# A change to a kernel

A Trainium2 kernel in Tile. Each change is traced through the code before it is run; then its result is given, and at the end why.

## The inputs

From the reference program:

~~~python
D_MODEL = 1024
BATCH = 1
SEQ = 1024
DEPTH = 1
N_HEADS = 16
HEAD_DIM = D_MODEL // N_HEADS
D_ATTN = N_HEADS * HEAD_DIM
BLOCK_Q = 128
SB_SCALE = HEAD_DIM ** -0.5
POOL_WINDOWS = (2, 4, 8, 16)
N_POOL_GROUPS = len(POOL_WINDOWS)
D_POOL = D_MODEL
POOL_GROUP_DIM = D_POOL // N_POOL_GROUPS
SPLITS = (D_ATTN, D_ATTN, D_ATTN, D_ATTN, D_POOL, D_POOL, D_MODEL, D_MODEL)
IN_COLS = sum(SPLITS)
EPS = 1e-6
kernel_name = "hybrid_stickbreak_pool_block"
_drawn_inputs = setup_inputs
def setup_inputs(seed: int = 0) -> dict:
    key = jax.random.key(seed)
    ks = jax.random.split(key, 13)
    f32 = jnp.float32
    nrm = lambda k, shape, s: jax.random.normal(k, shape, f32) * s
    return {
        "x": nrm(ks[0], (BATCH, SEQ, D_MODEL), 1.0),
        "c": nrm(ks[1], (BATCH, D_MODEL), 1.0),
        "norm_gain": 1.0 + nrm(ks[2], (DEPTH, D_MODEL), 0.05),
        "w_ada": nrm(ks[3], (DEPTH, D_MODEL, 3 * D_MODEL), 0.5 * D_MODEL ** -0.5),
        "b_ada": nrm(ks[4], (DEPTH, 3 * D_MODEL), 0.01),
        "w_in": nrm(ks[5], (DEPTH, D_MODEL, IN_COLS), D_MODEL ** -0.5),
        "pool_w": nrm(ks[6], (DEPTH, N_POOL_GROUPS, POOL_GROUP_DIM, POOL_GROUP_DIM), POOL_GROUP_DIM ** -0.5),
        "pool_scale": 1.0 + nrm(ks[7], (DEPTH, D_POOL), 0.1),
        "w_branch_a": nrm(ks[8], (DEPTH, D_ATTN, D_MODEL), D_ATTN ** -0.5),
        "w_branch_b": nrm(ks[9], (DEPTH, D_POOL, D_MODEL), D_POOL ** -0.5),
        "w_out": nrm(ks[10], (DEPTH, D_MODEL, D_MODEL), D_MODEL ** -0.5),
        "final_gain": 1.0 + nrm(ks[11], (D_MODEL,), 0.05),
    }
def setup_inputs(seed=0):
    import zlib
    import numpy as np
    out = dict(_drawn_inputs(seed))
    spreads = {}
    factors = {'norm_gain': 5.294, 'b_ada': 8.0, 'pool_scale': 5.329}
    for name, (base, spread) in spreads.items():
        noise = np.random.default_rng([zlib.crc32(name.encode()), seed]).standard_normal(out[name].shape)
        drawn = base * np.exp(spread * noise) if base else spread * noise
        out[name] = __import__('jax').numpy.asarray(drawn.astype(out[name].dtype))
    for name, factor in factors.items():
        out[name] = (out[name] * factor).astype(out[name].dtype)
    return out
~~~

## The kernel

This version passes the check below.

~~~python
from contextlib import ExitStack
from itertools import cycle
import concourse.bass as bass
import concourse.tile as tile
from concourse import mybir
from concourse._compat import with_exitstack
from concourse.masks import make_identity
F32 = mybir.dt.float32
F32R = mybir.dt.float32r
AF = mybir.ActivationFunctionType
ALU = mybir.AluOpType
PSUM = bass.MemoryType.PSUM
P = 128
D = 1024
S = 1024
KB = D // P
NP = 8
QUANTA = (70,) * 8
GATES = (0, 1, 2, 1, 2, 1, 1, 2)
HT_ORDER = ((0, 0), (0, 2), (1, 0), (1, 2), (0, 1), (0, 3), (1, 1), (1, 3))
LEAD = {0: 3, 1: 3, 2: 3, 3: 3}
NBE = 4
SHARE = (7,) * 8
DEPTH = 2
FIRST = (32, 30)
Z_TAGS = ("z",)
BANKS = {"pj": 2, "z": 3, "av": 1, "tr": 2}
NRAW = {1: 2, 2: 1, 3: 2}
NWT = 3
MOVED = (0, 1)
PLAIN = 12
LO_V = (1, 0, 1, 0, 1, 0, 1, 0)
LO_PB = (1, 1, 1, 1, 2, 2, 2, 2)
HD = 64
BUSY = (6, 3, 3, 3, 6, 2, 0, 2)
EPS = 1e-6
WINDOWS = (2, 4, 8, 16)
CQ, CK, CV, CZA, CU, CZB, CMA, CMB = (8 * i for i in range(8))
@with_exitstack
def block_kernel(ctx, tc, a, out):
    nc = tc.nc
    v, act, gp = nc.vector, nc.scalar, nc.gpsimd
    def pool(name, **kw):
        return tc.tile_pool(name=name, bufs=1, reuse_waits="tile", **kw)
    const = ctx.enter_context(pool("const"))
    big = ctx.enter_context(pool("big"))
    wts = ctx.enter_context(pool("wts"))
    dram = ctx.enter_context(tc.tile_pool(name="dram", bufs=1, space=bass.MemoryType.DRAM))
    psp = ctx.enter_context(tc.tile_pool(name="psp", bufs=2, space=PSUM))
    def bank(tag, name):
        return psp.tile([P, 512], F32, tag=tag, bufs=BANKS[tag], name=name)
    ga_d = dram.tile([NP, P, S], F32, name="ga_d")
    sa_d = dram.tile([KB, P, S], F32, name="sa_d")
    g_d = dram.tile([1, D], F32, name="g_d")
    v_d = dram.tile([NP, P, 8, 4 * HD], F32, name="v_d")
    sb_d = dram.tile([KB, P, S], F32, name="sb_d")
    pb_d = dram.tile([KB, P, S], F32, name="pb_d")
    u_d = dram.tile([KB, P, S], F32, name="u_d")
    wl_d = dram.tile([5 * KB, P, D], F32, name="wl_d")
    ident = const.tile([P, P], F32, name="ident")
    make_identity(nc, ident)
    ones = const.tile([P, P], F32, name="ones")
    gp.memset(ones, 1.0)
    mhalf = const.tile([P, 8], F32, name="mhalf")
    gp.memset(mhalf, -0.5)
    vecs = const.tile([P, 40], F32, name="vecs")
    nc.sync.dma_start(vecs, a["vecs"])
    c_v, gain_v, psc_v = vecs[:, 0:8], vecs[:, 8:16], vecs[:, 16:24]
    bada_v = vecs[:, 24:40]
    pinned = [False]
    def order(op):
        def issue(*args, **kw):
            ins = op(*args, **kw)
            if pinned[0]:
                tc.keep_in_program_order(ins)
        return issue
    mm = order(nc.tensor.matmul)
    def transpose(dst, src):
        order(nc.tensor.transpose)(dst, src, ident)
    def split(src, shape, pl, tag, bufs, hi_eng, lo_eng, name):
        hl = pl.tile([shape[0], 2] + list(shape[1:]), F32R, tag=tag, bufs=bufs, name=name)
        hi, lo = hl[:, 0], hl[:, 1]
        copy_to(hi_eng, hi, src)
        lo_eng.tensor_tensor(lo, src, hi.bitcast(F32), op=ALU.subtract)
        return hi, lo
    def copy_to(eng, dst, src):
        if eng is act:
            act.copy(dst, src)
        elif eng is gp:
            gp.tensor_scalar(dst, src, 1.0, 0.0, op0=ALU.mult, op1=ALU.add)
        else:
            v.tensor_copy(dst, src)
    def load_w(src, name, hi_eng, lo_eng):
        raw = raws[-1].tile([P, KB, P], F32, tag="raw", bufs=NRAW[len(raws)], name=name + "_raw")
        nc.sync.dma_start(raw.rearrange("p k c -> p (k c)"), src)
        return split(raw, [P, KB, P], wts, "whl", 2, hi_eng, lo_eng, name)
    tiles = []
    gates = [c + j for j in range(KB) for c in (CMA, CMB)]
    for p in range(NP):
        tiles += [CK + p, CQ + p] + [gates.pop(0) for _ in range(GATES[p])] + [CZA + p]
    tiles += gates
    early_lo = iter(range(PLAIN, len(tiles)))
    def make_lo(pl, n):
        for _ in range(n):
            i = next(early_lo)
            raw = pl.tile([P, D], F32, tag="lraw", bufs=3, name=f"l{i}_raw")
            nc.sync.dma_start(raw, a["w_in"][tiles[i]])
            hi = pl.tile([P, D], F32R, tag="lhi", bufs=1, name=f"l{i}_hi")
            act.copy(hi, raw)
            v.tensor_sub(raw.bitcast(F32R), raw, hi.bitcast(F32))
            nc.sync.dma_start(wl_d[i], raw)
    def load_parts(i, name):
        if i < PLAIN:
            return load_w(a["w_in"][tiles[i]], name, act, gp)
        raw = raws[-1].tile([P, KB, P], F32, tag="raw", bufs=NRAW[len(raws)], name=name + "_raw")
        nc.sync.dma_start(raw.rearrange("p k c -> p (k c)"), a["w_in"][tiles[i]])
        hl = wts.tile([P, 2, KB, P], F32R, tag="whl", bufs=2, name=name)
        nc.sync.dma_start(hl[:, 1].rearrange("p k c -> p (k c)").bitcast(F32), wl_d[i])
        act.copy(hl[:, 0], raw)
        return hl[:, 0], hl[:, 1]
    def mm3(ps, whl, mhl, kbs, mov, first=True, last=True):
        (wh, wl), (mh, ml) = whl, mhl
        n = len(kbs)
        for i, kb in enumerate(kbs):
            for j, (w, m) in enumerate(((wh, mh), (wh, ml), (wl, mh))):
                mm(
                    ps, w[:, kb], mov(m, kb),
                    start=first and i == 0 and j == 0, stop=last and i == n - 1 and j == 2,
                )
    hT = big.tile([P, 2, KB, S], F32R, tag="hm", bufs=1, name="hT")
    h_hi, h_lo = hT[:, 0], hT[:, 1]
    def hmov(sh):
        return lambda m, kb: m[:, kb, sh * 512:sh * 512 + 512]
    def project(ct, name, use, he, le):
        whl = load_w(a["w_in"][ct], name, he, le)
        for sh in range(2):
            ps = bank("pj", f"{name}_{sh}")
            mm3(ps, whl, (h_hi, h_lo), range(KB), hmov(sh))
            use(sh, ps)
    def sigmoid_out(pl, bufs, dst, name):
        def use(sh, ps):
            sg = pl.tile([P, 512], F32, tag="sg", bufs=bufs, name=f"{name}_sg{sh}")
            act.activation(sg, ps, AF.Sigmoid)
            act.dma_start(dst[:, sh * 512:sh * 512 + 512], sg)
        return use
    def copy_out(pl, bufs, dst, name):
        def use(sh, ps):
            sg = pl.tile([P, 512], F32, tag="sg", bufs=bufs, name=f"{name}_sg{sh}")
            act.copy(sg, ps)
            act.dma_start(dst[:, sh * 512:sh * 512 + 512], sg)
        return use
    rest = ExitStack()
    raws = [rest.enter_context(pool("raw"))]
    early = ExitStack()
    first = early.enter_context(pool("first"))
    with pool("init") as init:
        sig = const.tile([P, 8], F32, name="csig")
        act.activation(sig, c_v, AF.Sigmoid)
        sc = const.tile([P, 8], F32, name="csilu")
        v.tensor_mul(sc, c_v, sig)
        affb = const.tile([P, 8], F32, name="affb")
        v.scalar_tensor_tensor(affb, bada_v[:, 8:16], 1.0, gain_v, ALU.add, ALU.mult)
        mod = [init.tile([P, 2], F32, name=f"mod{kb}") for kb in range(KB)]
        xs = [init.tile([P, D], F32, name=f"x{sb}") for sb in range(4)]
        def load(dst, src):
            tc.keep_in_program_order(nc.sync.dma_start(dst, src))
        def load_x(sb):
            if sb in (4, 6):
                pr = init.tile([P, 2, D], F32, tag="wa", bufs=3, name=f"x{sb}")
                xs.extend([pr[:, 0], pr[:, 1]])
            load(xs[sb], a["x"][sb * P:(sb + 1) * P, :])
        def norm_x(sb):
            st = init.tile([P, 4], F32, tag="st", bufs=4, name=f"st{sb}")
            junk = init.tile([P, D], F32, tag="junk", bufs=1, name=f"junk{sb}")
            act.activation(junk, xs[sb], AF.Square, accum_out=st[:, 0:1])
            gp.tensor_scalar(st[:, 1:2], st[:, 0:1], 1.0 / D, EPS, op0=ALU.mult, op1=ALU.add)
            gp.tensor_tensor(st[:, 2:3], st[:, 1:2], mhalf[:, 0:1], op=ALU.pow)
            v.tensor_scalar_mul(xs[sb], xs[sb], st[:, 2:3])
        was = {}
        def load_mod(kb, parts=1):
            was[kb] = init.tile([P, KB, 2 * P], F32, tag="wa", bufs=3, name=f"wa{kb}")
            n = KB // parts
            for i in range(parts):
                load(was[kb][:, i * n:i * n + n].rearrange("p k c -> p (k c)"), a["w_mod"][kb][:, i * n * 2 * P:(i + 1) * n * 2 * P])
        def modulation(kb):
            if kb == KB:
                return
            wa = was.pop(kb)
            acc = init.tile([P, 2 * P], F32, tag="acc", bufs=2, name=f"acc{kb}")
            v.tensor_scalar_mul(acc, wa[:, 0], sc[:, 0:1])
            for k in range(1, KB):
                v.scalar_tensor_tensor(acc, wa[:, k], sc[:, k:k + 1], acc, ALU.mult, ALU.add)
            mps = bank("av", f"mps{kb}")
            for i in range(2):
                mm(mps[:, i:i + 1], acc[:, i * P:(i + 1) * P], ones[:, 0:1], start=True, stop=True)
            order(act.activation)(mod[kb][:, 0:1], mps[:, 0:1], AF.Identity, bias=bada_v[:, kb:kb + 1])
            order(act.activation)(mod[kb][:, 1:2], mps[:, 1:2], AF.Identity, bias=affb[:, kb:kb + 1], scale=gain_v[:, kb:kb + 1])
        def busy(n, mov=ident):
            for _ in range(n):
                mm(accs[NA - 1][:, :P], ones, mov, start=True, stop=True)
        xts = {}
        def turn_x(sh, kb):
            pt = xts[sh, kb] = bank("tr", f"xt{sh}_{kb}")
            for i in range(4):
                transpose(pt[:, i * P:(i + 1) * P], xs[4 * sh + i][:, kb * P:(kb + 1) * P])
                if (sh, kb) == (0, 0) and i < 3:
                    busy(BUSY[1 + i])
        def make_h(sh, kb, lo_eng):
            hf = init.tile([P, 512], F32, tag="hf", bufs=3, name=f"hf{sh}_{kb}")
            order(act.activation)(hf, xts.pop((sh, kb)), AF.Identity, bias=mod[kb][:, 0:1], scale=mod[kb][:, 1:2])
            sl = slice(sh * 512, sh * 512 + 512)
            order(act.copy)(h_hi[:, kb, sl], hf)
            lo_eng.tensor_sub(h_lo[:, kb, sl], hf, h_hi[:, kb, sl].bitcast(F32))
        NA = 6
        tags = ("pj", "pj", "z", "z", "z", "tr")
        def first_w(i):
            raw = raws[-1].tile([P, KB, P], F32, tag="raw", bufs=NRAW[len(raws)], name=f"wu{i}_raw")
            load(raw.rearrange("p k c -> p (k c)"), a["w_in"][CU + i])
            pl, tag, n = (first, "whl0", NA) if i < NA else (wts, "whl", 2)
            hl = pl.tile([P, 2, KB, P], F32R, tag=tag, bufs=n, name=f"wu{i}")
            order(act.copy)(hl[:, 0], raw)
            gp.tensor_sub(hl[:, 1], raw, hl[:, 0].bitcast(F32))
            return hl[:, 0], hl[:, 1]
        use = [copy_out(first, 3, u_d[i], f"u{i}") for i in range(KB)]
        load_mod(0, 2)
        for sb in range(4):
            load_x(sb)
            norm_x(sb)
        whl, accs = [], [bank(t, f"ua{i}") for i, t in enumerate(tags)]
        h = (h_hi, h_lo)
        pinned[0] = True
        for kb in range(KB + 1):
            kp, sl = kb - 1, slice(0, 512)
            for kind in ("wm" if kb == 0 else "mw"):
                if kind == "m" and kb + 1 < KB:
                    load_mod(kb + 1)
                if kind == "w" and kb < NA:
                    whl.append(first_w(kb))
            todo = [(i, k) for i in range(min(kb, NA)) for k in range(0 if i == kp else kp, kb)]
            for n, (i, k) in enumerate(todo):
                if n == 1:
                    modulation(kb)
                    if kb == 2:
                        busy(BUSY[6])
                mm(accs[i], whl[i][0][:, k], h_hi[:, k, sl], start=k == 0, stop=False)
                mm(accs[i], whl[i][1][:, k], h_hi[:, k, sl], start=False, stop=False)
            if len(todo) < 2:
                if kb < 2:
                    busy(BUSY[4 * kb], was[0][:, 0, :P] if kb == 0 else ident)
                modulation(kb)
            for i, k in todo:
                mm(accs[i], whl[i][0][:, k], h_lo[:, k, sl], start=False, stop=k == KB - 1)
            if kb < KB:
                if kb == 0:
                    turn_x(0, 0)
                make_h(0, kb, gp)
                if kb + 1 < KB:
                    turn_x(0, kb + 1)
                if kb < 2:
                    busy(BUSY[5 + 2 * kb])
        pinned[0] = False
        for i in range(NA, KB):
            whl.append(first_w(i))
        for sb in range(4, 8):
            load_x(sb)
        for i in range(NA):
            use[i](0, accs[i])
        for sb in range(4, 8):
            norm_x(sb)
        for i in range(NA, KB):
            ps = bank("pj", f"u{i}_0")
            mm3(ps, whl[i], h, range(KB), hmov(0))
            use[i](0, ps)
        for kb in range(KB):
            turn_x(1, kb)
            make_h(1, kb, v)
    with pool("vp") as vp:
        def load_wv(hf, k2):
            raw = raws[-1].tile([P, 2, 512], F32, tag="raw", bufs=NRAW[len(raws)], name=f"wv{hf}_{k2}_raw")
            nc.sync.dma_start(raw.rearrange("p k c -> p (k c)"), a["w_v"][hf, k2])
            return split(raw, [P, 2, 512], vp, "wv", 6, act, v, f"wv{hf}_{k2}")
        wv = [[load_wv(0, k2) for k2 in range(4)]]
        for i in reversed(range(KB)):
            ps = bank("pj", f"u{i}_1")
            mm3(ps, whl[i], h, range(KB), hmov(1))
            use[i](1, ps)
            make_lo(vp, 1)
        for hf in range(2):
            if hf == 0:
                wv.append([load_wv(1, k2) for k2 in range(4)])
            for sb in range(8):
                ss = slice(sb * P, (sb + 1) * P)
                ps = bank("pj", f"v{sb}_{hf}")
                for kb in range(KB):
                    hh, hl = h_hi[:, kb, ss], h_lo[:, kb, ss]
                    wh, wl = (w[:, kb % 2] for w in wv[hf][kb // 2])
                    for n, (l, w) in enumerate(((hh, wh), (hh, wl), (hl, wh))):
                        mm(ps, l, w, start=kb == 0 and n == 0, stop=kb == KB - 1 and n == 2)
                vo = vp.tile([P, 8, 2, HD], F32R, tag="vo", bufs=3, name=f"vo{sb}_{hf}")
                pv = ps.rearrange("p (h d) -> p h d", d=HD)
                act.copy(vo[:, :, 0], pv)
                v.tensor_sub(vo[:, :, 1], pv, vo[:, :, 0].bitcast(F32))
                nc.sync.dma_start(
                    v_d[4 * hf:4 * hf + 4, :, sb].rearrange("n p c -> p n c"),
                    vo.rearrange("p (n h) i d -> p n (h i d)", h=2).bitcast(F32),
                )
                make_lo(vp, LO_V[sb])
    early.close()
    with pool("pb") as pb:
        invn = pb.tile([P, 16], F32, name="invn")
        for j in range(16):
            gp.memset(invn[:, j:j + 1], 1.0 / (16 - j))
        gb = pb.tile([P, 2, KB, S], F32R, name="gb")
        for g, win in enumerate(WINDOWS):
            dhl = []
            for cb in range(2):
                j = 2 * g + cb
                u = pb.tile([P, S + 16], F32, tag="u", bufs=2, name=f"u{j}")
                v.memset(u[:, S:], 0.0)
                nc.sync.dma_start(u[:, :S], u_d[j])
                cur, n, step = u, S + 16, 1
                while step < win:
                    nxt = pb.tile([P, S + 16], F32, tag="win", bufs=2, name=f"win{j}_{step}")
                    n -= step
                    v.tensor_add(nxt[:, :n], cur[:, :n], cur[:, step:step + n])
                    cur, step = nxt, 2 * step
                t0 = S - win + 1
                d = pb.tile([P, S], F32, tag="win", bufs=2, name=f"d{j}")
                v.scalar_tensor_tensor(d[:, :t0], cur[:, :t0], 1.0 / win, u[:, :t0], ALU.mult, ALU.subtract)
                tl = pb.tile([P, 16], F32, tag="tl", bufs=2, name=f"tl{j}")
                v.tensor_mul(tl[:, :win - 1], cur[:, t0:S], invn[:, 16 - win + 1:])
                v.tensor_sub(d[:, t0:], tl[:, :win - 1], u[:, t0:S])
                dhl.append(split(d, [P, S], pb, "dhl", 3, v, v, f"dhl{j}"))
            praw = raws[-1].tile([P, 2, 256], F32, tag="raw", bufs=NRAW[len(raws)], name=f"praw{g}")
            nc.sync.dma_start(praw, a["pool_w"][g].rearrange("(k p) d -> p k d", p=P))
            ph, pl_ = split(praw, [P, 2, 256], pb, "phl", 1, v, v, f"phl{g}")
            for ob in range(2):
                j = 2 * g + ob
                zs = [pb.tile([P, 512], F32, tag="zs", bufs=3, name=f"zs{j}_{sh}") for sh in range(2)]
                def silu(sh, ps):
                    act.activation(zs[sh], ps, AF.Sigmoid)
                    v.tensor_mul(zs[sh], ps, zs[sh])
                project(CZB + j, f"wzb{j}", silu, v, gp)
                for sh in range(2):
                    sl = slice(sh * 512, sh * 512 + 512)
                    ps = bank("tr", f"pool{j}_{sh}")
                    for cb in range(2):
                        (dh, dl) = dhl[cb]
                        oc = slice(ob * P, ob * P + P)
                        for i, (w, m) in enumerate(((ph, dh), (ph, dl), (pl_, dh))):
                            mm(ps, w[:, cb, oc], m[:, sl], start=cb == 0 and i == 0, stop=cb == 1 and i == 2)
                    z = zs[sh]
                    v.scalar_tensor_tensor(z, ps, psc_v[:, j:j + 1], z, ALU.mult, ALU.mult)
                    act.copy(gb[:, 0, j, sl], z)
                    v.tensor_sub(gb[:, 1, j, sl], z, gb[:, 0, j, sl].bitcast(F32))
        gacc, bg = (pb.tile([P, S + 16], F32, tag="u", bufs=2, name=n)[:, :D] for n in ("gacc", "bg"))
        nc.sync.dma_start(bg, a["b_gate"].broadcast_to([P, D]))
        for j in range(KB):
            sm = [pb.tile([P, 512], F32, tag="zs", bufs=3, name=f"sm{j}_{sh}") for sh in range(2)]
            whl = load_w(a["w_branch_b"][j], f"wb{j}", v, gp)
            wg = raws[-1].tile([P, D], F32, tag="raw", bufs=NRAW[len(raws)], name=f"wg{j}")
            nc.sync.dma_start(wg, a["w_gate"][j * P:(j + 1) * P, :])
            if j == 0:
                v.tensor_scalar_mul(gacc, wg, sc[:, 0:1])
            else:
                v.scalar_tensor_tensor(gacc, wg, sc[:, j:j + 1], gacc, ALU.mult, ALU.add)
            for sh in range(2):
                ps = bank("pj", f"pb{j}_{sh}")
                mm3(ps, whl, (gb[:, 0], gb[:, 1]), range(KB), hmov(sh))
                act.copy(sm[sh], ps)
                nc.sync.dma_start(pb_d[j][:, sh * 512:sh * 512 + 512], sm[sh])
            make_lo(pb, LO_PB[j])
        for hf in range(2):
            sl = slice(hf * 512, hf * 512 + 512)
            ps = bank("z", f"gate{hf}")
            mm(ps, ones, gacc[:, sl], start=True, stop=True)
            v.tensor_add(bg[:, sl], ps, bg[:, sl])
        nc.sync.dma_start(g_d, bg[0:1, :])
    first_ws = {i: load_parts(i, f"w{tiles[i]}_{i}") for i in range(2)}
    rest.close()
    with pool("at") as at:
        raws.append(at)
        pair = {}
        klz = [at.tile([P, 2, S], F32R, name=f"kl{i}") for i in range(2)]
        for t_ in klz:
            for h in range(2):
                gp.memset(t_[64 * (1 - h):64 * (1 - h) + 64, h].bitcast(F32), 0.0)
        def pair_tiles(p, use):
            def tile_(tag, shape, dt=F32R):
                return at.tile([P] + shape, dt, tag=tag, bufs=2, name=f"{tag}_{p}")
            if use is use_k:
                pair[p] = dict(kh=tile_("kh", [2, S]), kl=klz[p % 2])
            elif use is use_q:
                pair[p]["q"] = [tile_(f"q{h}", [S]) for h in range(2)]
            elif use is use_za:
                pair[p].update(vv=tile_("vv", [8, 2, 2, HD]), za=tile_("za", [S], F32))
        def half(h):
            return slice(64 * h, 64 * h + 64)
        def use_q(p, sh, ps):
            qs, sl = pair[p]["q"], slice(sh * 512, sh * 512 + 512)
            for h in range(2):
                r, o = half(h), half(1 - h)
                act.copy(qs[h][r, sl], ps[r])
                v.tensor_sub(qs[h][o, sl], ps[r], qs[h][r, sl].bitcast(F32))
        def use_k(p, sh, ps):
            kh, kl, sl = pair[p]["kh"], pair[p]["kl"], slice(sh * 512, sh * 512 + 512)
            for h in range(2):
                r, o = half(h), half(1 - h)
                act.copy(kh[r, h, sl], ps[r])
                v.tensor_sub(kl[r, h, sl], ps[r], kh[r, h, sl].bitcast(F32))
                act.dma_start(kh[o, h, sl].bitcast(F32), kh[r, h, sl].bitcast(F32))
        def load_v(p):
            nc.sync.dma_start(pair[p]["vv"].rearrange("p b h i d -> p (b h i d)").bitcast(F32), v_d[p].rearrange("p b c -> p (b c)"))
        def use_za(p, sh, ps):
            z = pair[p]["za"][:, sh * 512:sh * 512 + 512]
            act.activation(z, ps, AF.Sigmoid)
            v.tensor_mul(z, ps, z)
        def projections():
            todo = []
            gates = [(c + j, j, d_) for j in range(KB) for c, d_ in ((CMA, sa_d), (CMB, sb_d))]
            for p in range(NP):
                todo += [(CK + p, p, use_k), (CQ + p, p, use_q)]
                todo += [gates.pop(0) for _ in range(GATES[p])]
                todo.append((CZA + p, p, use_za))
            todo += gates
            ws = first_ws
            def load(i):
                if i < len(todo) and i not in ws:
                    ct = todo[i][0]
                    assert ct == tiles[i]
                    ws[i] = load_parts(i, f"w{ct}_{i}")
            for i, (ct, p, use) in enumerate(todo):
                load(i)
                load(i + 1)
                pair_tiles(p, use)
                if use is use_za:
                    load_v(p)
                gate = use not in (use_k, use_q, use_za)
                if gate:
                    out_ = sigmoid_out(wts, 1, use[p], f"m{ct}")
                for sh in range(2):
                    ps = bank("pj", f"p{ct}_{sh}")
                    for kb in range(KB):
                        wh, wl = ws[i]
                        for n, (w, m) in enumerate(((wh, h_hi), (wh, h_lo), (wl, h_hi))):
                            mm(ps, w[:, kb], m[:, kb, sh * 512:sh * 512 + 512], start=kb == 0 and n == 0, stop=kb == KB - 1 and n == 2)
                        if kb < KB - 1:
                            yield (ct, sh, kb)
                    if gate:
                        out_(sh, ps)
                    else:
                        use(p, sh, ps)
                    yield (ct, sh, KB - 1)
                del ws[i]
        unit_rows = {}
        z_tags = cycle(Z_TAGS)
        def z_items(u):
            p, h, t = u
            st = pair[p]
            rows = unit_rows[u] = []
            if t in MOVED:
                nr = 32 * (15 - 4 * t)
                turned = at.tile([P, 4, 480], F32, tag="turned", bufs=1, name=f"turned{p}_{h}_{t}")
            for qb in (2 * t, 2 * t + 1):
                n0 = qb * P
                W = S - n0
                om = at.tile([P, S], F32, tag="om", bufs=2, name=f"om{p}_{h}_{qb}")
                if t in MOVED:
                    be = at.tile([P, S], F32, tag="be0", bufs=2, name=f"be{p}_{h}_{qb}")
                else:
                    be = at.tile([P, S - 512], F32, tag="be", bufs=NBE, name=f"be{p}_{h}_{qb}")
                nch = (W + 511) // 512
                b0 = 0
                for i in range(nch):
                    n = -(-((W - b0) // P) // (nch - i)) * P
                    zp = bank(next(z_tags), f"z{p}_{h}_{qb}_{i}")
                    ks, qsl = slice(n0 + b0, n0 + b0 + n), slice(n0, n0 + P)
                    mm(zp[:, :n], st["q"][h][:, qsl], st["kh"][:, h, ks], start=True, stop=False)
                    mm(zp[:, :n], st["q"][h][:, qsl], st["kl"][:, h, ks], start=False, stop=True)
                    act.activation(om[:, b0:b0 + n], zp[:, :n], AF.Sigmoid, scale=-0.125)
                    act.activation(be[:, b0:b0 + n], zp[:, :n], AF.Sigmoid, scale=0.125)
                    b0 += n
                    if i == 0:
                        for tl, fill in ((om, 1.0), (be, 0.0)):
                            gp.affine_select(out=tl[:, :P], in_=tl[:, :P], pattern=[[1, P]], compare_op=ALU.is_gt, fill=fill, base=0, channel_multiplier=-1)
                    if i == nch - 1:
                        v.tensor_tensor_scan(om[:, :W], om[:, :W], om[:, :W], 1.0, ALU.mult, ALU.min)
                        v.tensor_mul(be[:, 1:W], be[:, 1:W], om[:, :W - 1])
                        if t in MOVED:
                            b1 = qb - 2 * t
                            dst = turned[:, :, :nr].rearrange("p j (b c) -> p b j c", c=32)[:, b1::2]
                            v.transpose(dst, be[:, :W].rearrange("p (b j c) -> p b j c", j=4, c=32))
                        else:
                            rows.append(be)
                    yield
            if t in MOVED:
                wm = at.tile([P, 4, 480], F32, tag="moved", bufs=2, name=f"moved{p}_{h}_{t}")
                for i in range(4):
                    for j in range(4):
                        nc.sync.dma_start(wm[32 * j:32 * j + 32, i, :nr], turned[32 * i:32 * i + 32, j, :nr])
                rows.append(wm)
        def take(u, kp):
            p, h, t = u
            off, n = (0, 96) if kp == t else (96 + 128 * (kp - t - 1), 128)
            wm = unit_rows[u][0]
            wt = at.tile([P, 2, 4, 128], F32R, tag="wt", bufs=NWT, name=f"wt{p}_{h}_{t}_{kp}")
            act.copy(wt[:, 0, :, :n], wm[:, :, off:off + n])
            v.tensor_sub(wt[:, 1, :, :n], wm[:, :, off:off + n], wt[:, 0, :, :n].bitcast(F32))
            return wt, [(2 * t + 1, 32, 64), (2 * t, 0, 32)] if kp == t else [(2 * kp, 0, 64), (2 * kp + 1, 64, 64)]
        def turn(u, kp):
            p, h, t = u
            if t in MOVED:
                return take(u, kp)
            rows, k0 = unit_rows[u], 2 * t
            pt = bank("tr", f"wt{p}_{h}_{t}_{kp}")
            blocks, off = [], 0
            for kb in (2 * kp, 2 * kp + 1):
                qn = min(2, kb - k0 + 1)
                for i in range(qn):
                    col = (kb - k0 - i) * P
                    transpose(pt[:, off + i * P:off + (i + 1) * P], rows[i][:, col:col + P])
                blocks.append((kb, off, qn * P))
                off += qn * P
            wt = at.tile([P, 2, 512], F32R, tag="wt", bufs=NWT, name=f"wt{p}_{h}_{t}_{kp}")
            act.copy(wt[:, 0, :off], pt[:, :off])
            v.tensor_sub(wt[:, 1, :off], pt[:, :off], wt[:, 0, :off].bitcast(F32))
            return wt, blocks if kp > t else blocks[::-1]
        def product(u, kp, wt, blocks):
            p, h, t = u
            vv = pair[p]["vv"]
            if kp == t:
                i = units.index(u) % 2
                avs[u] = av_bank[:, 256 * i:256 * i + 256]
            for j, (kb, o, n) in enumerate(blocks):
                for i in range(2):
                    if t in MOVED:
                        b0 = 2 - n // 32
                        dst = avs[u].rearrange("p (b i c) -> p i b c", b=2, c=32)[:, :, b0:]
                        mov = wt[:, i, :, o:o + n].rearrange("p i (b c) -> p i b c", c=32)
                    else:
                        dst, mov = avs[u][:, :n], wt[:, i, o:o + n]
                    mm(
                        dst, vv[:, kb, h].rearrange("p a d -> p (a d)"), mov,
                        start=kp == t and j == 0 and i == 0, stop=kp == 3 and j == 1 and i == 1,
                    )
        def finish(u):
            p, h, t = u
            del unit_rows[u]
            av, r = avs.pop(u), half(h)
            if h == 0:
                both[t] = at.tile([P, 256], F32, tag="tp", bufs=3, name=f"tp{p}_{t}")
            tp = both[t]
            act.copy(tp[r], av[64:128])
            v.tensor_add(tp[r], av[0:64], tp[r])
            if h == 1:
                n = 128 if t in MOVED else 256
                for c0 in range(0, 256, n):
                    c1 = t * 256 + (256 - n - c0)
                    gp.tensor_mul(tp[:, c0:c0 + n], tp[:, c0:c0 + n], pair[p]["za"][:, c1:c1 + n])
                    nc.sync.dma_start(ga_d[p][:, c1:c1 + n], tp[:, c0:c0 + n])
            if (h, t) == HT_ORDER[-1]:
                del pair[p]
        avs = {}
        av_bank = bank("av", "avs")
        both = {}
        units = [(p, h, t) for p in range(NP) for h, t in HT_ORDER]
        ahead = {}
        for i, u in enumerate(units):
            ahead.setdefault(i - LEAD[u[2]], []).append(u)
        proj = projections()
        def fill(n):
            for _ in range(n):
                if next(proj, None) is None:
                    return
        def n_z(u):
            return 4 if u[2] < 2 else 2
        chunks = [(u, kp) for u in units for kp in range(u[2], 4)]
        turned_ = []
        def turn_next():
            c = len(turned_)
            if c < len(chunks):
                turned_.append(turn(*chunks[c]))
        def av_items(u):
            c = chunks.index((u, u[2]))
            for kp in range(u[2], 4):
                turn_next()
                yield
                product(u, kp, *turned_[c])
                turned_[c] = None
                c += 1
                if kp == 3:
                    finish(u)
                yield
        def first_items():
            for _ in range(DEPTH):
                turn_next()
                yield
        def step(zus, i, quanta):
            gens = [(z_items(zu), n_z(zu)) for zu in zus]
            if i == -1:
                gens.append((first_items(), DEPTH))
            if i >= 0:
                gens.append((av_items(units[i]), 2 * (4 - units[i][2])))
            order = sorted(((k + 0.5) / n, j) for j, (g, n) in enumerate(gens) for k in range(n))
            done = 0
            for k, (_, j) in enumerate(order):
                next(gens[j][0])
                upto = quanta * (k + 1) // len(order)
                fill(upto - done)
                done = upto
            for g, _ in gens:
                assert next(g, None) is None
        fill(FIRST[0])
        pinned[0] = True
        early_ = sorted(s_ for s_ in ahead if s_ < 0)
        for n, s_ in enumerate(early_):
            step(ahead[s_], s_, FIRST[1] * (n + 1) // len(early_) - FIRST[1] * n // len(early_))
        for p in range(NP):
            used = 0
            for k in range(8):
                upto = QUANTA[p] * sum(SHARE[:k + 1]) // sum(SHARE)
                step(ahead.get(p * 8 + k, []), p * 8 + k, upto - used)
                used = upto
        pinned[0] = False
    with pool("fin") as fin:
        raws.append(fin)
        NK = 20
        def k4(shape, name, dt=F32):
            return fin.tile(shape, dt, tag="k4", bufs=NK, name=name)
        def load_ga(sh):
            ga = []
            for p in range(NP):
                r_ = fin.tile([P, 512], F32, tag="gr", bufs=3, name=f"gr{sh}_{p}")
                nc.sync.dma_start(r_, ga_d[p][:, sh * 512:sh * 512 + 512])
                g_ = k4([P, 2, 512], f"ga{sh}_{p}", F32R)
                act.copy(g_[:, 0], r_)
                v.tensor_sub(g_[:, 1], r_, g_[:, 0].bitcast(F32))
                ga.append(g_)
            return ga
        def load_wo(kb):
            wr = fin.tile([P, D], F32, tag="wor", bufs=2, name=f"wor{kb}")
            nc.sync.dma_start(wr, a["w_out"][kb * P:(kb + 1) * P, :])
            act.copy(wo[:, 0, kb], wr)
            gp.tensor_sub(wo[:, 1, kb], wr, wo[:, 0, kb].bitcast(F32))
        ga = load_ga(0)
        fill(10000)
        bg = fin.tile([P, D], F32, name="bg")
        nc.sync.dma_start(bg, g_d.broadcast_to([P, D]))
        fg = fin.tile([P, D], F32, name="fg")
        nc.sync.dma_start(fg, a["final_gain"].broadcast_to([P, D]))
        wo = big.tile([P, 2, KB, D], F32R, tag="hm", bufs=1, name="wo")
        for sh in range(2):
            sl = slice(sh * 512, sh * 512 + 512)
            ms = []
            for j in range(KB):
                whl = load_w(a["w_branch_a"][j], f"wa{sh}_{j}", act, v)
                s_ = fin.tile([P, 512], F32, tag="s_", bufs=2, name=f"s{sh}_{j}")
                nc.sync.dma_start(s_, sa_d[j][:, sl])
                m_ = fin.tile([P, 512], F32, tag="m_", bufs=2, name=f"m{sh}_{j}")
                nc.sync.dma_start(m_, sb_d[j][:, sl])
                b_ = fin.tile([P, 512], F32, tag="b_", bufs=2, name=f"b{sh}_{j}")
                nc.sync.dma_start(b_, pb_d[j][:, sl])
                v.tensor_mul(m_, m_, b_)
                ps = bank("pj", f"pa{sh}_{j}")
                n = 0
                for p in range(NP):
                    for w, m in ((whl[0], ga[p][:, 0]), (whl[0], ga[p][:, 1]), (whl[1], ga[p][:, 0])):
                        mm(ps, w[:, p], m, start=n == 0, stop=n == 23)
                        n += 1
                v.tensor_mul(s_, ps, s_)
                v.tensor_add(m_, m_, s_)
                ms.append(split(m_, [P, 512], fin, "k4", NK, v, v, f"mhl{sh}_{j}"))
                if sh == 0:
                    load_wo(j)
            if sh == 0:
                ga = load_ga(1)
            for i in range(4):
                sb = 4 * sh + i
                ss = slice(i * P, (i + 1) * P)
                y = fin.tile([P, D], F32, tag="y", bufs=2, name=f"y{sb}")
                nc.sync.dma_start(y, a["x"][sb * P:(sb + 1) * P, :])
                q = fin.tile([P, 8], F32, tag="qq", bufs=2, name=f"qq{sb}")
                edges = (0, 512, 768, 1024) if sb == 7 else (0, 512, 1024)
                pieces = [slice(b0, b1) for b0, b1 in zip(edges, edges[1:])]
                for c_, cl in enumerate(pieces):
                    w_ = cl.stop - cl.start
                    ps = bank(("z", "tr")[c_ % 2], f"o{sb}_{c_}")[:, :w_]
                    n = 0
                    for kb in range(KB):
                        mh, ml = ms[kb][0][:, ss], ms[kb][1][:, ss]
                        for l, w in ((mh, wo[:, 0, kb, cl]), (mh, wo[:, 1, kb, cl]), (ml, wo[:, 0, kb, cl])):
                            mm(ps, l, w, start=n == 0, stop=n == 23)
                            n += 1
                    t_ = fin.tile([P, 512], F32, tag="t_", bufs=2, name=f"t{sb}_{c_}")[:, :w_]
                    v.tensor_mul(t_, ps, bg[:, cl])
                    v.tensor_add(y[:, cl], y[:, cl], t_)
                    act.activation(t_, y[:, cl], AF.Square, accum_out=q[:, c_:c_ + 1])
                    if c_ == 0:
                        gp.tensor_scalar(q[:, 3:4], q[:, 0:1], 1.0 / D, EPS, op0=ALU.mult, op1=ALU.add)
                    else:
                        v.scalar_tensor_tensor(q[:, 3 + c_:4 + c_], q[:, c_:c_ + 1], 1.0 / D, q[:, 2 + c_:3 + c_], ALU.mult, ALU.add)
                    if sb == 7:
                        (gp if c_ == 0 else v).tensor_mul(y[:, cl], y[:, cl], fg[:, cl])
                gp.tensor_tensor(q[:, 7:8], q[:, 2 + len(pieces):3 + len(pieces)], mhalf[:, 0:1], op=ALU.pow)
                for hf in range(2):
                    cl = slice(hf * 512, hf * 512 + 512)
                    o_ = out[sb * P:(sb + 1) * P, cl]
                    if sb < 7:
                        v.scalar_tensor_tensor(y[:, cl], y[:, cl], q[:, 7:8], fg[:, cl], ALU.mult, ALU.mult)
                        nc.sync.dma_start(o_, y[:, cl])
                    elif hf == 0:
                        act.mul(y[:, cl], y[:, cl], q[:, 7:8])
                        act.dma_start(o_, y[:, cl])
                    else:
                        v.tensor_scalar_mul(y[:, cl], y[:, cl], q[:, 7:8])
                        nc.sync.dma_start(o_, y[:, cl])
def kernel(x, c, norm_gain, w_ada, b_ada, w_in, pool_w, pool_scale,
           w_branch_a, w_branch_b, w_out, final_gain):
    import numpy as np
    import concourse.bacc as bacc
    from concourse.bass_utils import run_bass_kernel_spmd
    def cols(t):
        return np.asarray(t).reshape(-1, P).T
    def col_tiles(w):
        w = np.asarray(w)
        k, n = w.shape
        t = w.reshape(k // P, P, n // P, P).transpose(2, 1, 0, 3)
        return np.ascontiguousarray(t).reshape(n // P, P, k)
    b = np.asarray(b_ada)[0]
    wm = np.asarray(w_ada)[0]
    w_mod = wm[:, :2 * D].reshape(KB, P, 2, KB, P).transpose(3, 1, 0, 2, 4)
    b_mod = cols(b[:2 * D])
    w_v = np.asarray(w_in)[0][:, 2 * D:3 * D].reshape(4, 2, P, 2, 512).transpose(3, 0, 2, 1, 4)
    arrays = {
        "x": np.ascontiguousarray(np.asarray(x)[0, ::-1]),
        "vecs": np.ascontiguousarray(np.concatenate(
            [cols(np.asarray(c)[0]), cols(np.asarray(norm_gain)[0]), cols(np.asarray(pool_scale)[0]), b_mod], axis=1)),
        "b_gate": np.ascontiguousarray(b[2 * D:][None]),
        "final_gain": np.ascontiguousarray(np.asarray(final_gain)[None]),
        "w_mod": np.ascontiguousarray(w_mod).reshape(KB, P, 2 * D),
        "w_gate": np.ascontiguousarray(wm[:, 2 * D:]),
        "w_in": col_tiles(np.asarray(w_in)[0]),
        "w_v": np.ascontiguousarray(w_v).reshape(2, 4, P, D),
        "pool_w": np.ascontiguousarray(np.asarray(pool_w)[0]),
        "w_branch_a": col_tiles(np.asarray(w_branch_a)[0]),
        "w_branch_b": col_tiles(np.asarray(w_branch_b)[0]),
        "w_out": np.ascontiguousarray(np.asarray(w_out)[0]),
    }
    nc = bacc.Bacc("TRN2", target_bir_lowering=False, num_devices=1, dynamic_dma_scratch_size=2048)
    aps = {k: nc.dram_tensor(f"in_{k}", t.shape, F32, kind="ExternalInput").ap() for k, t in arrays.items()}
    out = nc.dram_tensor("out_y", (S, D), F32, kind="ExternalOutput").ap()
    with tile.TileContext(nc, schedule_with_timeline_sim=True) as tc:
        block_kernel(tc, aps, out)
    r = run_bass_kernel_spmd(nc, [{f"in_{k}": t for k, t in arrays.items()}], core_ids=[0])
    y = np.asarray(r.results[0]["out_y"])
    return np.ascontiguousarray(y[::-1])[None]
~~~

## The check

Each version is built for the chip and then run in the instruction-level simulator with its race detector on. The run must end, and the outputs must be finite and agree with the reference within bounds. A version can fail by a data race, a semaphore race, a deadlock, NaN or inf, wrong values, a read of memory that it has not written, or a refusal by the build. The simulator fills memory that was never written with NaN and refuses most reads of bytes that still belong to an earlier tile. Tile gives a tile its slot at its first write; tiles of one tag take their slots in the order in which the code first writes them, while other ready work may be reordered; a deadlock over slots is found when the kernel is built.

## Change 1, to the kernel above

~~~diff
--- before.py
+++ after.py
@@ -19,18 +19,16 @@
 GATES = (0, 1, 2, 1, 2, 1, 1, 2)
 HT_ORDER = ((0, 0), (0, 2), (1, 0), (1, 2), (0, 1), (0, 3), (1, 1), (1, 3))
 LEAD = {0: 3, 1: 3, 2: 3, 3: 3}
-NBE = 4
+NBE = (4, 4)
 SHARE = (7,) * 8
 DEPTH = 2
 FIRST = (32, 30)
 Z_TAGS = ("z",)
 BANKS = {"pj": 2, "z": 3, "av": 1, "tr": 2}
-NRAW = {1: 2, 2: 1, 3: 2}
-NWT = 3
-MOVED = (0, 1)
-PLAIN = 12
-LO_V = (1, 0, 1, 0, 1, 0, 1, 0)
-LO_PB = (1, 1, 1, 1, 2, 2, 2, 2)
+NWT = 4
+PLAIN = 8
+LO_V = (1, 1, 1, 1, 1, 1, 1, 0)
+LO_PB = (1, 1, 1, 1, 1, 1, 2, 2)
 HD = 64
 BUSY = (6, 3, 3, 3, 6, 2, 0, 2)
 EPS = 1e-6
@@ -91,7 +89,7 @@
         else:
             v.tensor_copy(dst, src)
     def load_w(src, name, hi_eng, lo_eng):
-        raw = raws[-1].tile([P, KB, P], F32, tag="raw", bufs=NRAW[len(raws)], name=name + "_raw")
+        raw = wts.tile([P, KB, P], F32, tag="raw", bufs=2, name=name + "_raw")
         nc.sync.dma_start(raw.rearrange("p k c -> p (k c)"), src)
         return split(raw, [P, KB, P], wts, "whl", 2, hi_eng, lo_eng, name)
     tiles = []
@@ -112,7 +110,7 @@
     def load_parts(i, name):
         if i < PLAIN:
             return load_w(a["w_in"][tiles[i]], name, act, gp)
-        raw = raws[-1].tile([P, KB, P], F32, tag="raw", bufs=NRAW[len(raws)], name=name + "_raw")
+        raw = wts.tile([P, KB, P], F32, tag="raw", bufs=2, name=name + "_raw")
         nc.sync.dma_start(raw.rearrange("p k c -> p (k c)"), a["w_in"][tiles[i]])
         hl = wts.tile([P, 2, KB, P], F32R, tag="whl", bufs=2, name=name)
         nc.sync.dma_start(hl[:, 1].rearrange("p k c -> p (k c)").bitcast(F32), wl_d[i])
@@ -149,8 +147,6 @@
             act.copy(sg, ps)
             act.dma_start(dst[:, sh * 512:sh * 512 + 512], sg)
         return use
-    rest = ExitStack()
-    raws = [rest.enter_context(pool("raw"))]
     early = ExitStack()
     first = early.enter_context(pool("first"))
     with pool("init") as init:
@@ -214,7 +210,7 @@
         NA = 6
         tags = ("pj", "pj", "z", "z", "z", "tr")
         def first_w(i):
-            raw = raws[-1].tile([P, KB, P], F32, tag="raw", bufs=NRAW[len(raws)], name=f"wu{i}_raw")
+            raw = wts.tile([P, KB, P], F32, tag="raw", bufs=2, name=f"wu{i}_raw")
             load(raw.rearrange("p k c -> p (k c)"), a["w_in"][CU + i])
             pl, tag, n = (first, "whl0", NA) if i < NA else (wts, "whl", 2)
             hl = pl.tile([P, 2, KB, P], F32R, tag=tag, bufs=n, name=f"wu{i}")
@@ -276,7 +272,7 @@
             make_h(1, kb, v)
     with pool("vp") as vp:
         def load_wv(hf, k2):
-            raw = raws[-1].tile([P, 2, 512], F32, tag="raw", bufs=NRAW[len(raws)], name=f"wv{hf}_{k2}_raw")
+            raw = wts.tile([P, 2, 512], F32, tag="raw", bufs=2, name=f"wv{hf}_{k2}_raw")
             nc.sync.dma_start(raw.rearrange("p k c -> p (k c)"), a["w_v"][hf, k2])
             return split(raw, [P, 2, 512], vp, "wv", 6, act, v, f"wv{hf}_{k2}")
         wv = [[load_wv(0, k2) for k2 in range(4)]]
@@ -331,7 +327,7 @@
                 v.tensor_mul(tl[:, :win - 1], cur[:, t0:S], invn[:, 16 - win + 1:])
                 v.tensor_sub(d[:, t0:], tl[:, :win - 1], u[:, t0:S])
                 dhl.append(split(d, [P, S], pb, "dhl", 3, v, v, f"dhl{j}"))
-            praw = raws[-1].tile([P, 2, 256], F32, tag="raw", bufs=NRAW[len(raws)], name=f"praw{g}")
+            praw = wts.tile([P, 2, 256], F32, tag="raw", bufs=2, name=f"praw{g}")
             nc.sync.dma_start(praw, a["pool_w"][g].rearrange("(k p) d -> p k d", p=P))
             ph, pl_ = split(praw, [P, 2, 256], pb, "phl", 1, v, v, f"phl{g}")
             for ob in range(2):
@@ -358,7 +354,7 @@
         for j in range(KB):
             sm = [pb.tile([P, 512], F32, tag="zs", bufs=3, name=f"sm{j}_{sh}") for sh in range(2)]
             whl = load_w(a["w_branch_b"][j], f"wb{j}", v, gp)
-            wg = raws[-1].tile([P, D], F32, tag="raw", bufs=NRAW[len(raws)], name=f"wg{j}")
+            wg = wts.tile([P, D], F32, tag="raw", bufs=2, name=f"wg{j}")
             nc.sync.dma_start(wg, a["w_gate"][j * P:(j + 1) * P, :])
             if j == 0:
                 v.tensor_scalar_mul(gacc, wg, sc[:, 0:1])
@@ -376,10 +372,7 @@
             mm(ps, ones, gacc[:, sl], start=True, stop=True)
             v.tensor_add(bg[:, sl], ps, bg[:, sl])
         nc.sync.dma_start(g_d, bg[0:1, :])
-    first_ws = {i: load_parts(i, f"w{tiles[i]}_{i}") for i in range(2)}
-    rest.close()
     with pool("at") as at:
-        raws.append(at)
         pair = {}
         klz = [at.tile([P, 2, S], F32R, name=f"kl{i}") for i in range(2)]
         for t_ in klz:
@@ -423,7 +416,7 @@
                 todo += [gates.pop(0) for _ in range(GATES[p])]
                 todo.append((CZA + p, p, use_za))
             todo += gates
-            ws = first_ws
+            ws = {}
             def load(i):
                 if i < len(todo) and i not in ws:
                     ct = todo[i][0]
@@ -458,17 +451,12 @@
             p, h, t = u
             st = pair[p]
             rows = unit_rows[u] = []
-            if t in MOVED:
-                nr = 32 * (15 - 4 * t)
-                turned = at.tile([P, 4, 480], F32, tag="turned", bufs=1, name=f"turned{p}_{h}_{t}")
             for qb in (2 * t, 2 * t + 1):
                 n0 = qb * P
                 W = S - n0
                 om = at.tile([P, S], F32, tag="om", bufs=2, name=f"om{p}_{h}_{qb}")
-                if t in MOVED:
-                    be = at.tile([P, S], F32, tag="be0", bufs=2, name=f"be{p}_{h}_{qb}")
-                else:
-                    be = at.tile([P, S - 512], F32, tag="be", bufs=NBE, name=f"be{p}_{h}_{qb}")
+                g = t // 2
+                be = at.tile([P, S - 512 * g], F32, tag=f"be{g}", bufs=NBE[g], name=f"be{p}_{h}_{qb}")
                 nch = (W + 511) // 512
                 b0 = 0
                 for i in range(nch):
@@ -486,31 +474,10 @@
                     if i == nch - 1:
                         v.tensor_tensor_scan(om[:, :W], om[:, :W], om[:, :W], 1.0, ALU.mult, ALU.min)
                         v.tensor_mul(be[:, 1:W], be[:, 1:W], om[:, :W - 1])
-                        if t in MOVED:
-                            b1 = qb - 2 * t
-                            dst = turned[:, :, :nr].rearrange("p j (b c) -> p b j c", c=32)[:, b1::2]
-                            v.transpose(dst, be[:, :W].rearrange("p (b j c) -> p b j c", j=4, c=32))
-                        else:
-                            rows.append(be)
+                        rows.append(be)
                     yield
-            if t in MOVED:
-                wm = at.tile([P, 4, 480], F32, tag="moved", bufs=2, name=f"moved{p}_{h}_{t}")
-                for i in range(4):
-                    for j in range(4):
-                        nc.sync.dma_start(wm[32 * j:32 * j + 32, i, :nr], turned[32 * i:32 * i + 32, j, :nr])
-                rows.append(wm)
-        def take(u, kp):
-            p, h, t = u
-            off, n = (0, 96) if kp == t else (96 + 128 * (kp - t - 1), 128)
-            wm = unit_rows[u][0]
-            wt = at.tile([P, 2, 4, 128], F32R, tag="wt", bufs=NWT, name=f"wt{p}_{h}_{t}_{kp}")
-            act.copy(wt[:, 0, :, :n], wm[:, :, off:off + n])
-            v.tensor_sub(wt[:, 1, :, :n], wm[:, :, off:off + n], wt[:, 0, :, :n].bitcast(F32))
-            return wt, [(2 * t + 1, 32, 64), (2 * t, 0, 32)] if kp == t else [(2 * kp, 0, 64), (2 * kp + 1, 64, 64)]
         def turn(u, kp):
             p, h, t = u
-            if t in MOVED:
-                return take(u, kp)
             rows, k0 = unit_rows[u], 2 * t
             pt = bank("tr", f"wt{p}_{h}_{t}_{kp}")
             blocks, off = [], 0
@@ -533,14 +500,8 @@
                 avs[u] = av_bank[:, 256 * i:256 * i + 256]
             for j, (kb, o, n) in enumerate(blocks):
                 for i in range(2):
-                    if t in MOVED:
-                        b0 = 2 - n // 32
-                        dst = avs[u].rearrange("p (b i c) -> p i b c", b=2, c=32)[:, :, b0:]
-                        mov = wt[:, i, :, o:o + n].rearrange("p i (b c) -> p i b c", c=32)
-                    else:
-                        dst, mov = avs[u][:, :n], wt[:, i, o:o + n]
                     mm(
-                        dst, vv[:, kb, h].rearrange("p a d -> p (a d)"), mov,
+                        avs[u][:, :n], vv[:, kb, h].rearrange("p a d -> p (a d)"), wt[:, i, o:o + n],
                         start=kp == t and j == 0 and i == 0, stop=kp == 3 and j == 1 and i == 1,
                     )
         def finish(u):
@@ -553,11 +514,9 @@
             act.copy(tp[r], av[64:128])
             v.tensor_add(tp[r], av[0:64], tp[r])
             if h == 1:
-                n = 128 if t in MOVED else 256
-                for c0 in range(0, 256, n):
-                    c1 = t * 256 + (256 - n - c0)
-                    gp.tensor_mul(tp[:, c0:c0 + n], tp[:, c0:c0 + n], pair[p]["za"][:, c1:c1 + n])
-                    nc.sync.dma_start(ga_d[p][:, c1:c1 + n], tp[:, c0:c0 + n])
+                sl = slice(t * 256, t * 256 + 256)
+                gp.tensor_mul(tp, tp, pair[p]["za"][:, sl])
+                nc.sync.dma_start(ga_d[p][:, sl], tp)
             if (h, t) == HT_ORDER[-1]:
                 del pair[p]
         avs = {}
@@ -623,15 +582,14 @@
                 used = upto
         pinned[0] = False
     with pool("fin") as fin:
-        raws.append(fin)
         NK = 20
         def k4(shape, name, dt=F32):
             return fin.tile(shape, dt, tag="k4", bufs=NK, name=name)
         def load_ga(sh):
             ga = []
             for p in range(NP):
-                r_ = fin.tile([P, 512], F32, tag="gr", bufs=3, name=f"gr{sh}_{p}")
-                nc.sync.dma_start(r_, ga_d[p][:, sh * 512:sh * 512 + 512])
+                r_ = wts.tile([P, 512], F32, tag="gr", bufs=3, name=f"gr{sh}_{p}")
+                (act if sh == 0 else nc.sync).dma_start(r_, ga_d[p][:, sh * 512:sh * 512 + 512])
                 g_ = k4([P, 2, 512], f"ga{sh}_{p}", F32R)
                 act.copy(g_[:, 0], r_)
                 v.tensor_sub(g_[:, 1], r_, g_[:, 0].bitcast(F32))
@@ -641,7 +599,7 @@
             wr = fin.tile([P, D], F32, tag="wor", bufs=2, name=f"wor{kb}")
             nc.sync.dma_start(wr, a["w_out"][kb * P:(kb + 1) * P, :])
             act.copy(wo[:, 0, kb], wr)
-            gp.tensor_sub(wo[:, 1, kb], wr, wo[:, 0, kb].bitcast(F32))
+            v.tensor_sub(wo[:, 1, kb], wr, wo[:, 0, kb].bitcast(F32))
         ga = load_ga(0)
         fill(10000)
         bg = fin.tile([P, D], F32, name="bg")
~~~

### Trace

1. The diff, in order.
- Constants: NBE becomes (4, 4), NRAW and MOVED go, NWT 3→4, PLAIN 12→8, LO_V and LO_PB change.
- `load_w`, `load_parts`, `first_w`, `load_wv`, `praw`, `wg`: tag "raw" moves from the `raws` pools into `wts`, bufs 2.
- The `rest` pool, `raws` and `first_ws` go; `ws = {}`.
- `z_items`: `turned`, `moved`, the DVE transpose and the 16 DMAs per unit go; `be` gets tags be0 and be1.
- `take` goes; `turn` handles every t through bank "tr".
- `product`: one form of destination. `finish`: one multiply and one store of 256 columns.
- `load_ga`: "gr" moves to `wts`, and the sh 0 load is issued by act. `load_wo`: low part on DVE.

2. Do the low parts still cover every tile? `tiles` has 8·3 + 16 = 40 entries. PLAIN = 8 leaves indices 8..39, 32 rows. `make_lo(vp, 1)` runs 8 times, LO_V sums to 7 and runs for two hf (14), LO_PB sums to 10. 8+14+10 = 32: `next(early_lo)` never runs dry, and `wl_d[39]` is written before `load_parts(39)` reads it. Tiles 0..7 go through `load_w`.

3. `raw`: is every fill the same shape in bytes? [P,8,128], [P,2,512] and [P,D] are 4096 bytes; `praw` is 2048. Each has its DMA write before its copy and subtract, and those end its use. Two slots replace two before `at` and one inside it, so no wait is added. With `ws = {}`, trip 0 calls `load(0)` and `load(1)`, trip i adds i+1, and `del ws[i]` follows; two `whl` slots serve two live entries. The pinned matmuls of tile i precede those of i+1, so the fill of i+2 waits only for earlier PE work.

4. `be` widths: t=0 and 1 give g=0, 1024 columns, W up to 1024. t=2 and 3 give g=1, 512 columns, W = 512, 384, 256, 128. No access exceeds its tile.

5. Can `be` run out of slots? HT_ORDER alternates t in {0,1} and {2,3}. Unit 0 is written at step -3, unit 2 at -1, unit 4 at step 1. At step 1 be0 holds unit 2's two rows, and unit 0's rows were last transposed in step 0, so unit 4 takes those slots. Unit 3 at step 0 joins unit 1 in be1, and unit 5 at step 2 follows unit 1's turns in step 1. In the middle, unit 34 at step 31 needs unit 30 turned by step 30. At the end, unit 63 is written at step 60, after unit 59. Each wait points to transposes earlier in the pinned PE order. No cycle.

6. Does a turn run before its rows exist? Step -1 turns chunks 0 and 1, both of unit 0. Later turns run two chunks ahead; a t=3 unit has one chunk, so its turn reaches the following unit, whose rows were made at least two steps before. Turned but unused `wt` tiles number at most three, against NWT = 4. Each "tr" bank is released by the copy and the subtract of its turn.

7. The indices of `turn` for t=0. kp=0: kb 0 gives qn=1, column 0 of rows[0]; kb 1 gives qn=2, columns 128 of rows[0] and 0 of rows[1]; off = 384. kp=3: kb 7 gives rows[0][896:1024] and rows[1][768:896], inside W = 1024 and 896; off = 512, one bank. For t=1, kb 7 gives rows[0][640:768] and rows[1][512:640], again their last columns. Source, identity and destination are float32 throughout.

8. Accumulation. At kp==t the blocks come reversed, so kb=2t+1 with n=256 carries start and covers every column, and kb=2t with n=128 adds. The Trainium skill's PSUM page says a first_mm clears bits over the whole bank in the quadrants written. The two 256-column halves share a bank, but `av_items` finishes one unit's matmuls before the next unit's start, in pinned PE order, so no open group loses its bits. The reader's data is left alone by that clear.

9. Column order. `rows[i]` is query block 2t+i and lands in columns i·128, so `slice(t * 256, t * 256 + 256)` matches `za` and `ga_d`. The old swap belonged to the moved layout, which goes with it. `gp.tensor_mul` has SBUF operands only, written by both halves h.

10. Removed waits: the DMAs into `moved` and the reads of `turned` had no other consumer. The replacement chain is scan, multiply, transpose, copy, each a tracked tile access. `rows.append(be)` occurs after the multiply.

11. Space in `at`, bytes per partition. Before: const 1312, hm 65536, wts 16384+2048; at: kl, kh, q, vv 65536, za 8192, om 8192, be0 8192, be 8192, turned 7680, moved 15360, wt 12288, tp 3072, raw 4096. That is 226080. After: wts gains raw 8192 and gr 6144; at is 65536+8192+8192+16384+8192+16384+3072 = 125952; total 225568, below the passing figure.

12. Space in `vp` and `pb`. vp: first 55296, wv 49152, lraw 12288, lhi 4096, vo 12288. Without gr the total is 226592, as before; pb likewise stays 227040. If gr's 6144 were reserved from the opening of `wts`, they would be 232736 and 233184, above 229376 − 2048 = 227328. Are they? Every gr tile is first written in `fin`, after vp, pb and at have closed, and a slot is given at first write. On that rule gr does not count here. How the pool reserves an unused tag is not printed; this remains the thin point. fin totals 99616+122944 = 222560.

13. `load_ga(0)` on act: reads of `ga_d` follow the stores through the tracked DRAM tile. `act.copy` of r_ follows its DMA by tile dependency. The stores need only earlier work: the products and the `za` projections. `wor` low parts on DVE have two SBUF inputs that start at partition 0, same quadrant.

14. Weighing: counts, slots, columns and bits all close. The riskiest new access is the transpose of be0 rows for t=0 and 1, closed by the four slots of step 5 and the column sums of step 7. The remaining risk is a build refusal for space, if an unused tag of `wts` is reserved early. The forecast is a pass.

Verdict before the run: it passes the check (chance of passing: 72 in 100).

### Result

The version was refused by the build.

~~~text
ValueError: Not enough space for pool "vp" with 76 kb per partition, max_allocated=0 in MemoryType.SB. There was 70.5625 kb per partition left
  Pool allocated at kernel.py:273
  line 711, in kernel: block_kernel(tc, aps, out)
~~~

## Trying a fix

Step 12 holds this fault as its thin point, and step 14 repeats it: `wts` counts the 6144 bytes of "gr" from the start, so "vp", 76 kb, meets 70.5625 kb. The shortfall is 5568 bytes. `pb` would meet it too; only moving "gr" out of `wts` clears both.

~~~diff
--- before.py
+++ after.py
@@ -589,5 +589,5 @@
             ga = []
             for p in range(NP):
-                r_ = wts.tile([P, 512], F32, tag="gr", bufs=3, name=f"gr{sh}_{p}")
+                r_ = fin.tile([P, 512], F32, tag="gr", bufs=3, name=f"gr{sh}_{p}")
                 (act if sh == 0 else nc.sync).dma_start(r_, ga_d[p][:, sh * 512:sh * 512 + 512])
                 g_ = k4([P, 2, 512], f"ga{sh}_{p}", F32R)
~~~

Without "gr" in `wts`, 6144 bytes return against a shortfall of 5568, and `vp` and `pb` stand at the totals of the passing kernel, 226592 and 227040. `fin` stays at 222560. The act-issued loads now wait for tiles of `at` under "gr"; those uses do not need the projections left for `fill(10000)`, so no cycle appears. A slot deadlock hidden by the refusal is the remaining risk; a pass is likely. Chance of passing: 86 in 100.

The patched version passed the check.

The run confirms that the space in `wts` was the fault and that the rest of the change passes; the patched version was not run on a chip. The patch cures the fault for the check. "only moving" is too strong: `lraw` at `bufs=1` would free 8192 bytes in `vp` and `pb`. Given up is the separate space of `gr`: its loads wait for tiles of `at`. The act queue stays.

## Why change 1 failed

The rule is read from the sizes in the build's message and from the pass without "gr" in `wts`: a pool's full size, all its tags included, is taken for the pool's whole life. A tile's first write decides only when it takes a slot inside that space. Before the change `r_ = fin.tile(...)` protected these lines, because `fin` opens only after `vp`, `pb` and `at` have closed.

On a chip. The build refuses this version, so no program exists and nothing reaches a chip.

The trace in hindsight. Step 12 went wrong. It formed the sum that decides, 232736 against 227328 (short by 5408; the message's figures give 5568, and the 160 bytes between them change nothing), then dropped it with "On that rule gr does not count here". The rule that a tile gets its slot at its first write was taken, without a check, to govern the pool's own size too. Step 14 kept this as a remaining risk and still forecast a pass.

The printed code pointed the other way. `wts` is entered through `ctx` before every phase, while `init`, `vp`, `pb`, `at` and `fin` are opened and closed separately so that their space can be shared.

`pb` would have been short as well: the trace's 233184 recounts correctly. The other totals, in steps 11 and 12, also recount. Step 5 has a harmless slip: unit 1's two chunks are turned in step 0, not step 1, because two chunks are turned ahead in step -1 and four more in step 0; unit 5 at step 2 still comes later. Step 3 has one too: not every `raw` fill ends in a copy and a subtract, since `wg` is used only by the multiply into `gacc`, and `load_parts` from PLAIN on only copies its `raw`; the slot count stands. The patched version passed, so no second fault showed.

To carry over. When a tag moves from a short-lived pool to one opened earlier and closed later, add bufs × size of that tag to every phase that the longer pool spans, the phases before the tag's first write included.
